# A change to a kernel

A Trainium2 kernel in Tile for eight cores. Each change is traced through the code before it is run; then its result is given, and at the end why.

## The inputs

From the reference program:

~~~python
D_MODEL = 1024
BATCH = 1
SEQ = 256
DEPTH = 2
N_MIXERS = 2
HEAD_DIM = 64
N_HEADS = D_MODEL // HEAD_DIM
MIX_WIDTH = N_HEADS * HEAD_DIM
N_KV_A = max(1, N_HEADS // 8)
N_KV_B = max(1, N_HEADS // 4)
WINDOW = 128
MOBA_BLOCK = 256
MOBA_TOPK = 3
MOBA_Q_CHUNK = 16
ROPE_THETA = 10000.0
NORM_EPS = 1e-5
NEG = -1e30
N_LAYERS_A = (DEPTH + 1) // 2
N_LAYERS_B = DEPTH // 2
IN_A = 2 * MIX_WIDTH + 2 * N_KV_A * HEAD_DIM
IN_B = 2 * MIX_WIDTH + 2 * N_KV_B * HEAD_DIM
kernel_name = "hybrid_swa_sink_moba_gated"
_drawn_inputs = setup_float32
def setup_float32(seed: int = 0) -> dict:
    key = jax.random.key(0)
    ks = jax.random.split(key, 7)
    x = jax.random.normal(ks[0], (BATCH, SEQ, D_MODEL), jnp.float32)
    norm_g = 1.0 + 0.02 * jax.random.normal(ks[1], (DEPTH, D_MODEL), jnp.float32)
    w_in_a = jax.random.normal(ks[2], (N_LAYERS_A, D_MODEL, IN_A), jnp.float32) * D_MODEL ** -0.5
    sinks_a = jax.random.normal(ks[3], (N_LAYERS_A, N_HEADS), jnp.float32)
    w_in_b = jax.random.normal(ks[4], (N_LAYERS_B, D_MODEL, IN_B), jnp.float32) * D_MODEL ** -0.5
    w_out = jax.random.normal(ks[5], (DEPTH, MIX_WIDTH, D_MODEL), jnp.float32) * MIX_WIDTH ** -0.5
    final_g = 1.0 + 0.02 * jax.random.normal(ks[6], (D_MODEL,), jnp.float32)
    return {"x": x, "norm_g": norm_g, "w_in_a": w_in_a, "sinks_a": sinks_a,
            "w_in_b": w_in_b, "w_out": w_out, "final_g": final_g}
def setup_float32(seed=0):
    import zlib
    import numpy as np
    out = dict(_drawn_inputs(seed))
    spreads = {}
    factors = {'norm_g': 8.0, 'sinks_a': 3.151, 'final_g': 2.729}
    for name, (base, spread) in spreads.items():
        noise = np.random.default_rng([zlib.crc32(name.encode()), seed]).standard_normal(out[name].shape)
        drawn = base * np.exp(spread * noise) if base else spread * noise
        out[name] = __import__('jax').numpy.asarray(drawn.astype(out[name].dtype))
    for name, factor in factors.items():
        out[name] = (out[name] * factor).astype(out[name].dtype)
    return out
def setup_inputs():
    return {k: jnp.asarray(v).astype(jnp.bfloat16) for k, v in setup_float32(0).items()}
~~~

## The kernel

This version passes the check below. Lines that stand in the diff are not repeated here, as marked.

~~~python
# ... lines 1 to 5 stand in the diff
AX = mybir.AxisListType
BF = mybir.dt.bfloat16
F32 = mybir.dt.float32
F32R = mybir.dt.float32r
FP16 = mybir.dt.float16
ENG = mybir.EngineType
NEG = -1e30
GROUP = [list(range(8))]
# ... lines 14 to 60 stand in the diff
        tc.manual_schedule(engines={ENG.PE, ENG.Activation, ENG.DVE, ENG.SP}),
    ):
        def T(shape, name, dt=BF):
# ... lines 64 to 312 stand in the diff
~~~

## The check

Each version is built for the chip and then run in the instruction-level simulator with its race detector on. The run must end, and the outputs must be finite and agree with the reference within bounds. A version can fail by a data race, a semaphore race, a deadlock, NaN or inf, wrong values, a read of memory that it has not written, or a refusal by the build. The simulator fills memory that was never written with NaN and refuses most reads of bytes that still belong to an earlier tile. Tile gives a tile its slot at its first write; tiles of one tag take their slots in the order in which the code first writes them, while other ready work may be reordered; a deadlock over slots is found when the kernel is built.

## Change 1, to the kernel above

~~~diff
--- before.py
+++ after.py
@@ -1,5 +1,4 @@
 import numpy as np
-import ml_dtypes
 from concourse import mybir, bass
 ACT = mybir.ActivationFunctionType
 ALU = mybir.AluOpType
@@ -14,47 +13,18 @@
 def input_shard_spec():
     c = ("core_a", "core_b", "hbm")
     return {"w_out": (None, None, c), "sinks_a": (None, c), "final_g": (c,)}
-def _consts():
-    bf = ml_dtypes.bfloat16
-    i = np.arange(128)
-    ident = np.eye(128, dtype=np.float32)
-    causal = np.where(i[None, :] > i[:, None], NEG, 0.0)
-    swa = np.where(i[None, :] <= i[:, None], NEG, 0.0)
-    rot = np.zeros((64, 64), np.float32)
-    for j in range(32):
-        rot[j + 32, j] = -1.0
-        rot[j, j + 32] = 1.0
-    pq = np.zeros((128, 128), np.float32)
-    pq[:64, :64] = rot
-    pq[64:, 64:] = rot
-    ik = np.zeros((128, 128), np.float32)
-    ik[:64, :64] = np.eye(64)
-    ik[:64, 64:] = np.eye(64)
-    pk = np.zeros((128, 128), np.float32)
-    pk[:64, :64] = rot
-    pk[:64, 64:] = rot
-    sel = np.zeros((128, 64), np.float32)
-    sel[64:, :] = np.eye(64)
-    ones = np.ones((128, 128), np.float32)
-    pack = np.concatenate([ident, -ident, causal, swa, ones, sel], axis=1)
-    rpack = np.concatenate([ident, pq, ik, pk, ones / 32], axis=1)
+def _tables():
     pos = np.arange(256, dtype=np.float32)
     inv = np.float32(10000.0) ** (-np.arange(0, 64, 2, dtype=np.float32) / np.float32(64))
     ang = (pos[:, None] * inv[None, :]).astype(np.float32)
     cos, sin = np.cos(ang).T, np.sin(ang).T
-    tab = np.concatenate([np.tile(cos, (4, 1)), np.tile(sin, (4, 1))], axis=1)
-    return pack.astype(bf), rpack.astype(bf), tab.astype(np.float32)
+    return np.concatenate([np.tile(cos, (4, 1)), np.concatenate([sin, -sin, sin, -sin])], axis=1).astype(np.float32)
 def kernel(tc, ins, outs):
     nc = tc.nc
     x, norm_g, w_a, sinks, w_b, w_out, fg = (
         ins[k] for k in ("x", "norm_g", "w_in_a", "sinks_a", "w_in_b", "w_out", "final_g"))
     out = outs[0]
-    c_pack, c_rpack, c_tab = _consts()
-    d_rp = nc.inline_tensor(c_rpack, name="c_rpack")
-    d_pack = nc.inline_tensor(c_pack, name="c_pack")
-    d_tab = nc.inline_tensor(c_tab, name="c_tab")
-    pid_sp = nc.sync.partition_id()
-    pid_act = nc.scalar.partition_id()
+    d_tab = nc.inline_tensor(_tables(), name="c_tab")
     with (
         tc.sbuf_pool(name="sb", bufs=1) as sb,
         tc.psum_pool(name="ps", bufs=1) as ps,
@@ -64,249 +34,381 @@
             return sb.tile(shape, dt, name=name)
         def P(shape, name, tag, dt=F32):
             return ps.tile(shape, dt, name=name, tag=tag)
-        nc.scalar.preload_act_table_set("natural_log_exp_and_others")
-        eps = T([128, 1], "eps", F32)
-        nc.vector.memset(eps[:], 1e-5)
-        def rstd(o, i, name):
-            ln = T(list(i.shape), f"ln_{name}", F32)
-            nc.scalar.activation(out=ln[:], in_=i, func=ACT.Ln, bias=eps[:i.shape[0]])
-            nc.scalar.activation(out=o, in_=ln[:], func=ACT.Exp, scale=-0.5)
-        x_sb = T([128, 2, 1024], "x_sb")
+        def mm(o, a, b, start=False, stop=False):
+            nc.tensor.matmul(o, a, b, start=start, stop=stop, skip_group_check=True)
+        x_sb = [T([128, 1024], f"x_sb{i}") for i in range(2)]
+        nc.sync.dma_start(out=x_sb[0][:], in_=x[0, 0:128, :])
+        nc.scalar.dma_start(out=x_sb[1][:], in_=x[0, 128:256, :])
+        g_rows = T([8, 128], "g_rows")
+        nc.scalar.dma_start(out=g_rows[:], in_=norm_g[0].rearrange("(k p) -> k p", p=128))
+        pid = nc.sync.partition_id()
+        nc.scalar.preload_act_table_set("exp_and_others")
+        wq, wkv, wz = {}, {}, {}
+        offs = {"a": (w_a, 1024, 1152, 1280, 4), "b": (w_b, 1024, 1280, 1536, 2)}
+        for l in "ab":
+            for d, n in ((wq, "q"), (wkv, "kv"), (wz, "z")):
+                d[l] = T([128, 8, 128], f"w{n}_{l}")
+        def load_w(l, which):
+            w, k0, v0, z0, grp = offs[l]
+            r = w[0].rearrange("(k p) c -> p k c", p=128)
+            for n in which:
+                t, c0, c = {"q": (wq[l][:], pid * 128, 128), "k": (wkv[l][:, :, 0:64], (pid // grp) * 64 + k0, 64),
+                            "v": (wkv[l][:, :, 64:128], (pid // grp) * 64 + v0, 64), "z": (wz[l][:], pid * 128 + z0, 128)}[n]
+                nc.sync.dma_start(out=t, in_=r[:, :, bass.ds(c0, c)])
+        load_w("a", "qkv")
+        tab = T([128, 2, 256], "tab", F32)
+        nc.sync.dma_start(out=tab[:], in_=d_tab[:, :].rearrange("p (a t) -> p a t", a=2))
+        sk = T([128, 2], "sk")
+        nc.scalar.dma_start(out=sk[:], in_=sinks[0:1, :].broadcast_to([128, 2]))
+        load_w("a", "z")
+        xs = T([128, 2, 128], "xs")
+        nc.sync.dma_start(out=xs[:], in_=x[0].rearrange("(n p) d -> p n d", p=128)[:, :, bass.ds(pid * 128, 128)])
+        g1 = T([128, 1], "g1")
+        nc.sync.dma_start(out=g1[:], in_=norm_g[1, bass.ds(pid * 128, 128)].rearrange("(p o) -> p o", o=1))
+        wo = [T([128, 8, 128], f"wo{i}") for i in range(2)]
+        nc.sync.dma_start(out=wo[0][:], in_=w_out[0].rearrange("(k p) c -> p k c", p=128))
+        load_w("b", "qkvz")
+        nc.sync.dma_start(out=wo[1][:], in_=w_out[1].rearrange("(k p) c -> p k c", p=128))
+        fgb = T([128, 128], "fgb")
+        nc.sync.dma_start(out=fgb[:], in_=fg[:].rearrange("(o c) -> o c", o=1).broadcast_to([128, 128]))
         ident = T([128, 128], "ident")
-        xr = x[0].rearrange("(n p) d -> p n d", p=128)
-        nc.sync.dma_start(out=x_sb[:, 0, :], in_=xr[:, 0, :])
-        nc.scalar.dma_start(out=ident[:], in_=d_pack[:, 0:128])
-        nc.scalar.dma_start(out=x_sb[:, 1, :], in_=xr[:, 1, :])
-        g0 = T([128, 8], "g0")
-        nc.scalar.dma_start(out=g0[:], in_=norm_g[0].rearrange("(k p) -> p k", p=128))
-        wq, wkv, wz = {}, {}, {}
-        offs = {"a": (128, 1024, 1152, 1280, 4), "b": (128, 1024, 1280, 1536, 2)}
-        def load_w(l, w, e, pid):
-            _, k0, v0, z0, grp = offs[l]
-            wq[l] = T([128, 8, 128], f"wq_{l}")
-            wkv[l] = T([128, 8, 128], f"wkv_{l}")
-            wz[l] = T([128, 8, 128], f"wz_{l}")
-            r = w[0].rearrange("(k p) c -> p k c", p=128)
-            e.dma_start(out=wq[l][:], in_=r[:, :, bass.ds(pid * 128, 128)])
-            e.dma_start(out=wkv[l][:, :, 0:64], in_=r[:, :, bass.ds((pid // grp) * 64 + k0, 64)])
-            e.dma_start(out=wkv[l][:, :, 64:128], in_=r[:, :, bass.ds((pid // grp) * 64 + v0, 64)])
-            e.dma_start(out=wz[l][:], in_=r[:, :, bass.ds(pid * 128 + z0, 128)])
-        load_w("a", w_a, nc.sync, pid_sp)
-        tab = T([128, 2, 256], "tab", F32)
-        nc.scalar.dma_start(out=tab[:], in_=d_tab[:, :].rearrange("p (a t) -> p a t", a=2))
-        rp = T([128, 5, 128], "rp", F32R)
-        rpb = T([128, 5, 128], "rpb")
-        nc.scalar.dma_start(out=rpb[:], in_=d_rp[:, :].rearrange("p (a t) -> p a t", a=5))
-        nc.gpsimd.tensor_copy(rp[:], rpb[:])
-        idr, pq, ik, pk, o32 = (rp[:, i, :] for i in range(5))
-        pack = T([128, 576], "pack")
-        nc.scalar.dma_start(out=pack[:], in_=d_pack[:, 128:704])
-        negid, causal, swa, ones = (pack[:, 128 * i:128 * i + 128] for i in range(4))
-        sel = pack[:, 512:576]
-        sk = T([128, 2], "sk")
-        nc.gpsimd.dma_start(out=sk[:], in_=sinks[0:1, :].broadcast_to([128, 2]))
-        wo = T([128, 2, 8, 128], "wo")
-        xs = T([128, 2, 128], "xs")
-        nc.sync.dma_start(out=xs[:], in_=xr[:, :, bass.ds(pid_sp * 128, 128)])
-        g1 = T([128, 1], "g1")
-        nc.sync.dma_start(out=g1[:], in_=norm_g[1, bass.ds(pid_sp * 128, 128)].rearrange("(p o) -> p o", o=1))
-        nc.sync.dma_start(out=wo[:, 0], in_=w_out[0].rearrange("(k p) c -> p k c", p=128))
-        load_w("b", w_b, nc.sync, pid_sp)
-        nc.sync.dma_start(out=wo[:, 1], in_=w_out[1].rearrange("(k p) c -> p k c", p=128))
-        fgb = T([128, 128], "fgb")
-        nc.gpsimd.dma_start(out=fgb[:], in_=fg[:].rearrange("(o c) -> o c", o=1).broadcast_to([128, 128]))
+        causal = T([128, 128], "causal")
+        swa = T([128, 128], "swa")
+        pat = dict(base=0, pattern=[[-1, 128]], channel_multiplier=1)
+        nc.gpsimd.memset(ident[:], 0.0)
+        nc.gpsimd.affine_select(out=ident[:], in_=ident[:], compare_op=ALU.not_equal, fill=1.0, **pat)
+        nc.gpsimd.memset(causal[:], 0.0)
+        nc.gpsimd.affine_select(out=causal[:], in_=causal[:], compare_op=ALU.is_ge, fill=NEG, **pat)
+        nc.gpsimd.memset(swa[:], NEG)
+        nc.gpsimd.affine_select(out=swa[:], in_=swa[:], compare_op=ALU.is_ge, fill=0.0, **pat)
+        half = T([128, 2], "half", F32)
+        nc.vector.memset(half[:], -0.5)
+        ones = T([128, 1], "ones")
+        nc.vector.memset(ones[:], 1.0)
+        idr = T([128, 128], "idr", F32R)
+        swp = T([128, 128], "swp", F32R)
+        negid = T([128, 128], "negid")
+        nc.vector.tensor_copy(idr[:], ident[:])
+        v4 = lambda t: t[:].rearrange("p (h b c) -> p h b c", h=2, b=2)
+        for b in range(2):
+            nc.vector.tensor_copy(v4(swp)[:, :, b, :], v4(ident)[:, :, 1 - b, :])
+        idk = T([64, 2, 64], "idk", F32R)
+        swk = T([64, 2, 64], "swk", F32R)
+        for t, w in ((idk, idr), (swk, swp)):
+            nc.vector.tensor_copy(t[:], w[0:64, 0:64].unsqueeze(1).broadcast_to([64, 2, 64]))
+        nc.vector.tensor_scalar(out=negid[:], in0=ident[:], scalar1=-1.0, scalar2=None, op0=ALU.mult)
+        def rstd(o, i):
+            nc.vector.tensor_scalar(out=i, in0=i, scalar1=1e-5, scalar2=None, op0=ALU.add)
+            nc.gpsimd.tensor_tensor(out=o, in0=i, in1=half[:, 0:i.shape[1]], op=ALU.pow)
         junk = T([128, 1024], "junk")
         ssx = T([128, 2], "ssx", F32)
         rs = T([128, 2], "rs", F32)
-        rs_hi = T([128, 2], "rs_hi")
-        rs_lo = T([128, 2], "rs_lo")
+        rs_h = T([128, 2, 2], "rs_h", F32R)
         xT = T([128, 8, 256], "xT", F32R)
+        g0 = T([128, 8], "g0")
+        p_g = P([128, 8], "p_g", "F", BF)
+        px = [P([128, 8, 128], f"px{tt}", "RZ"[tt], BF) for tt in range(2)]
+        nc.tensor.transpose(p_g[:], g_rows[:], ident[0:8, 0:8])
         for tt in range(2):
-            px = P([128, 8, 128], f"px{tt}", f"A{tt}", BF)
             for k in range(8):
-                nc.tensor.transpose(px[:, k, :], x_sb[:, tt, 128 * k:128 * k + 128], ident[:])
-            nc.vector.tensor_tensor(out=xT[:, :, 128 * tt:128 * tt + 128], in0=px[:],
+                nc.tensor.transpose(px[tt][:, k, :], x_sb[tt][:, 128 * k:128 * k + 128], ident[:])
+            nc.scalar.activation(out=junk[:], in_=x_sb[tt][:], func=ACT.Square, scale=1.0 / 32,
+                                 accum_out=ssx[:, tt:tt + 1])
+        nc.vector.tensor_copy(g0[:], p_g[:])
+        for tt in range(2):
+            nc.vector.tensor_tensor(out=xT[:, :, 128 * tt:128 * tt + 128], in0=px[tt][:],
                                     in1=g0[:].unsqueeze(2).broadcast_to([128, 8, 128]), op=ALU.mult)
-            nc.scalar.activation(out=junk[:], in_=x_sb[:, tt, :], func=ACT.Square, scale=1.0 / 32,
-                                 accum_out=ssx[:, tt:tt + 1])
-        rstd(rs[:], ssx[:], "x")
-        nc.vector.tensor_copy(rs_hi[:], rs[:])
-        nc.vector.tensor_tensor(out=rs_lo[:], in0=rs[:], in1=rs_hi[:], op=ALU.subtract)
-        p_rs = P([128, 256], "p_rs", "B0")
-        for tt in range(2):
-            for i, r in enumerate((rs_hi, rs_lo)):
-                nc.tensor.matmul(p_rs[:, 128 * tt:128 * tt + 128], r[:, tt:tt + 1].broadcast_to([128, 128]), ident[:],
-                                 start=(i == 0), stop=(i == 1))
-        rsb = T([128, 256], "rsb", F32)
-        nc.vector.tensor_copy(rsb[:], p_rs[:])
-        wr = {}
-        for n, w, e in (("q", wq["a"], nc.scalar), ("kv", wkv["a"], nc.vector), ("z", wz["a"], nc.scalar)):
-            wr[n] = T([128, 8, 128], f"wr_{n}", F32R)
-            (e.copy if e is nc.scalar else e.tensor_copy)(wr[n][:], w[:])
-        wq["a"], wkv["a"], wz["a"] = wr["q"], wr["kv"], wr["z"]
-        def layer(l, hT, rsb):
-            tabr = T([128, 2, 256], f"tabr_{l}", F32)
+        sk8 = T([128, 2], "sk8")
+        nc.vector.tensor_scalar(out=sk8[:], in0=sk[:], scalar1=8.0, scalar2=None, op0=ALU.mult)
+        rstd(rs[:], ssx[:])
+        nc.vector.tensor_copy(rs_h[:, 0], rs[:])
+        nc.vector.tensor_tensor(out=rs_h[:, 1], in0=rs[:], in1=rs_h[:, 0], op=ALU.subtract)
+        def masks(l):
+            s = P([128, 2, 512], f"p_s_{l}", "S")
+            t = P([128, 2, 512], f"p_t_{l}", "T")
+            for h in range(2):
+                mm(s[:, h, 0:128], ident[:], causal[:], start=True)
+                mm(s[:, h, 258:386], ident[:], causal[:])
+                if l == "a":
+                    mm(s[:, h, 130:258], ident[:], swa[:])
+                    mm(s[:, h, 128:129], ident[:], sk8[:, h:h + 1])
+                    mm(s[:, h, 386:387], ident[:], sk8[:, h:h + 1])
+                mm(t[:, h, 0:128], causal[:], ident[:], start=True)
+                mm(t[:, h, 256:384], causal[:], ident[:])
+                if l == "a":
+                    mm(t[:, h, 128:256], swa[:], ident[:])
+            return s, t
+        class Layer:
+            def __init__(self, l):
+                self.l = l
+                self.S, self.T = masks(l)
+                self.qk = P([128, 2, 256], f"p_qk_{l}", "A0")
+                self.t12 = [T([128, 2, 2, 128], f"t12_{l}{tt}", F32R) for tt in range(2)]
+                self.vt = T([128, 256], f"vt_{l}", FP16)
+                self.qks = [T([128, 2, 128], f"qk_{l}{tt}", F32R) for tt in range(2)]
+                self.v = [T([128, 64], f"v_{l}{tt}", FP16) for tt in range(2)]
+                self.zs = T([128, 256], f"zs_{l}", F32)
+                self.gz = T([128, 256], f"gz_{l}", F32)
+                self.m = [T([128, 2], f"m_{l}{tt}") for tt in range(2)]
+                self.og = [T([128, 128], f"og_{l}{tt}", FP16) for tt in range(2)]
+            def cols(self, tt):
+                return slice(128 * tt, 128 * tt + 128)
+            def t_mul(self, tt, tab):
+                c = self.cols(tt)
+                for j in range(2):
+                    nc.vector.tensor_tensor(out=self.t12[tt][:, j], in0=self.qk[:, :, c],
+                                            in1=tab[:, j:j + 1, c].broadcast_to([128, 2, 128]), op=ALU.mult)
+            def v_mul(self, tt, rsb):
+                c = self.cols(tt)
+                nc.vector.tensor_tensor(out=self.vt[64:128, c], in0=self.qk[64:128, 1, c], in1=rsb[64:128],
+                                        op=ALU.mult)
+            def rope(self, tt):
+                if tt == 0:
+                    self.r = P([128, 2, 256], f"p_r_{self.l}", "R")
+                r, t = self.r, self.t12[tt]
+                c = self.cols(tt)
+                mm(r[:, 0, c], idr[:], t[:, 0, 0], start=(tt == 0))
+                mm(r[:, 0, c], swp[:], t[:, 1, 0])
+                for j, w in enumerate((idk, swk)):
+                    mm(r[:, 1, c], w[:].rearrange("p a b -> p (a b)"), t[0:64, j, 1],
+                       stop=(j == 1))
+            def v_tr(self, tt):
+                mm(self.S[:, tt, 400:464], self.vt[64:128, self.cols(tt)], ident[64:128, 64:128], stop=True)
+            def v_ev(self, tt):
+                nc.scalar.copy(self.v[tt][:], self.S[:, tt, 400:464])
+            def scores(self, tt):
+                for h in range(2):
+                    d = slice(64 * h, 64 * h + 64)
+                    q = self.qks[tt][d, 0, :]
+                    if tt == 0:
+                        mm(self.S[:, h, 0:128], q, self.qks[0][d, 1, :], stop=True)
+                    else:
+                        for b in range(2):
+                            mm(self.S[:, h, 130 + 128 * b:258 + 128 * b], q, self.qks[b][d, 1, :], stop=True)
+                for h in range(2):
+                    d = slice(64 * h, 64 * h + 64)
+                    q = self.qks[tt][d, 0, :]
+                    for b in range(tt + 1):
+                        mm(self.T[:, h, 128 * (tt + b):128 * (tt + b) + 128], self.qks[b][d, 1, :], q)
+            def max(self, tt):
+                n = 128 * (tt + 1) + (self.l == "a")
+                c = 130 * tt
+                nc.vector.tensor_reduce(out=self.m[tt][:], in_=self.S[:, :, c:c + n], axis=AX.X, op=ALU.max)
+            def sub_max(self, tt):
+                for h in range(2):
+                    w = self.m[tt][:, h:h + 1].broadcast_to([128, 128])
+                    if tt == 0:
+                        mm(self.T[:, h, 0:128], w, negid[:], stop=True)
+                    else:
+                        mm(self.T[:, h, 128:384], w, negid[:].unsqueeze(1).broadcast_to([128, 2, 128]), stop=True)
+            def sink_exp(self, tt):
+                e = T([128, 2], f"e{tt}", F32)
+                self.e = T([128, 2], f"eb{tt}")
+                nc.vector.tensor_tensor(out=e[:], in0=sk8[:], in1=self.m[tt][:], op=ALU.subtract)
+                nc.scalar.activation(out=self.e[:], in_=e[:], func=ACT.Exp, scale=0.125)
+            def exp(self, tt):
+                self.p = T([128, 2, 128 * (tt + 1)], f"pT_{self.l}{tt}")
+                nc.scalar.activation(out=self.p[:], in_=self.T[:, :, 128 * tt:128 * (2 * tt + 1)], func=ACT.Exp,
+                                     scale=0.125)
+            def z_ev(self, rsb):
+                for t, r in rsb:
+                    nc.vector.scalar_tensor_tensor(out=self.zs[:, t], in0=self.z[:, t], scalar=0.5, in1=r,
+                                                   op0=ALU.mult, op1=ALU.mult)
+                th = T([128, 256], f"th_{self.l}", F32)
+                nc.scalar.activation(out=th[:], in_=self.zs[:], func=ACT.Tanh)
+                nc.vector.scalar_tensor_tensor(out=self.gz[:], in0=th[:], scalar=1.0, in1=self.zs[:], op0=ALU.add,
+                                               op1=ALU.mult)
+            def pv(self, tt):
+                if tt == 0:
+                    self.o = P([128, 512], f"p_o_{self.l}", "Z")
+                p, o = self.p, self.o
+                den = self.S[:, 0, 480 + 2 * tt:482 + 2 * tt]
+                if self.l == "a":
+                    mm(den, ident[:], self.e[:])
+                for h in range(2):
+                    for b in range(tt + 1):
+                        mm(den[:, h:h + 1], p[:, h, 128 * b:128 * b + 128], ones[:], stop=(b == tt))
+                rf = T([128, 2], f"rf_{self.l}{tt}", FP16)
+                with nc.allow_low_precision("1/den is in (0, 1]; og is fp16 too"):
+                    nc.vector.reciprocal(rf[:], den)
+                for h in range(2):
+                    d = slice(64 * h, 64 * h + 64)
+                    for b in range(tt + 1):
+                        mm(o[d, self.cols(tt)], self.v[b][:], p[:, h, 128 * b:128 * b + 128],
+                           start=(b == 0 and tt == 0), stop=(b == tt))
+                u = T([128, 128], f"u_{self.l}{tt}", F32)
+                nc.vector.tensor_tensor(out=u[:], in0=o[:, self.cols(tt)], in1=self.gz[:, self.cols(tt)], op=ALU.mult)
+                c = slice(256 + 128 * tt, 384 + 128 * tt)
+                for h in range(2):
+                    mm(o[64 * h:64 * h + 64, c], rf[:, h:h + 1].broadcast_to([128, 64]), ident[:], stop=True)
+                nc.vector.tensor_tensor(out=self.og[tt][:], in0=u[:], in1=o[:, c], op=ALU.mult)
+        oa = [T([128, 8, 128], f"oa{i}", FP16) for i in range(2)]
+        ha = [T([128, 8, 128], f"ha{i}", FP16) for i in range(2)]
+        sa = [T([128, 8, 1], f"sa{i}", F32) for i in range(2)]
+        ob = [T([128, 8, 128], f"ob{i}", FP16) for i in range(2)]
+        fa = [T([128, 8, 130], f"fa{i}") for i in range(2)]
+        with tc.collective(replica_groups=GROUP, shared_outs=[t[:] for g in (oa, ha, sa, ob, fa) for t in g],
+                           sems=10) as cc:
+            sems = iter(cc.sems)
+            def send(dst, src):
+                s = next(sems)
+                i = cc.remote_dma_broadcast_einops(dst, src, remote_sem=s, repeat="R p f -> S p R f")
+                return lambda: cc.wait_inc(s, i, acquire=[dst])
+            A = Layer("a")
+            p_rs = P([128, 256], "p_rs", "F")
+            for tt in range(2):
+                for i in range(2):
+                    mm(p_rs[:, 128 * tt:128 * tt + 128], rs_h[:, i, tt:tt + 1].broadcast_to([128, 128]), idr[:],
+                       start=(i == 0 and tt == 0), stop=(i == 1))
+            wr = {n: T([128, 8, 128], f"wr_{n}", F32R) for n in ("q", "kv", "z")}
+            nc.scalar.copy(wr["q"][:, 0:4], wq["a"][:, 0:4])
+            nc.scalar.copy(wr["q"][:, 4:8], wq["a"][:, 4:8])
+            rsb = T([128, 256], "rsb", F32)
+            nc.scalar.copy(rsb[:], p_rs[:])
+            nc.vector.tensor_copy(wr["kv"][:, :, 0:64], wkv["a"][:, :, 0:64])
+            nc.vector.tensor_copy(wr["kv"][:, :, 64:128], wkv["a"][:, :, 64:128])
+            tabr = T([128, 2, 256], "tabr", F32)
             nc.vector.tensor_tensor(out=tabr[:], in0=tab[:], in1=rsb[:].unsqueeze(1).broadcast_to([128, 2, 256]),
                                     op=ALU.mult)
-            p_qk = P([128, 2, 256], f"p_qk_{l}", "A0")
-            for i, w in enumerate((wq[l], wkv[l])):
+            for i, n in enumerate(("q", "kv")):
                 for k in range(8):
-                    nc.tensor.matmul(p_qk[:, i, :], w[:, k, :], hT[:, k, :], start=(k == 0), stop=(k == 7))
-            p_z = P([128, 256], f"p_z_{l}", "A1")
+                    mm(A.qk[:, i, :], wr[n][:, k, :], xT[:, k, :], start=(k == 0 and i == 0), stop=(k == 7))
+            A.t_mul(0, tabr)
+            A.v_mul(0, rsb[:, 0:128])
+            A.rope(0)
+            A.v_tr(0)
+            nc.scalar.copy(A.qks[0][:], A.r[:, :, 0:128])
+            A.t_mul(1, tabr)
+            A.v_mul(1, rsb[:, 128:256])
+            nc.scalar.copy(wr["z"][:, 0:4], wz["a"][:, 0:4])
+            nc.vector.tensor_copy(wr["z"][:, 4:8], wz["a"][:, 4:8])
+            A.scores(0)
+            A.rope(1)
+            A.v_tr(1)
+            nc.scalar.copy(A.qks[1][:], A.r[:, :, 128:256])
+            A.max(0)
+            A.sub_max(0)
+            A.sink_exp(0)
+            A.exp(0)
+            A.v_ev(0)
+            A.scores(1)
+            A.z = P([128, 256], "p_z_a", "A0")
             for k in range(8):
-                nc.tensor.matmul(p_z[:], wz[l][:, k, :], hT[:, k, :], start=(k == 0), stop=(k == 7))
-            t12 = T([128, 2, 2, 256], f"t12_{l}", F32R)
-            for j in range(2):
-                nc.vector.tensor_tensor(out=t12[:, j], in0=p_qk[:],
-                                        in1=tabr[:, j:j + 1, :].broadcast_to([128, 2, 256]), op=ALU.mult)
-            vt = T([128, 256], f"vt_{l}", FP16)
-            nc.vector.tensor_tensor(out=vt[64:128], in0=p_qk[64:128, 1, :], in1=rsb[64:128], op=ALU.mult)
-            zs = T([128, 256], f"zs_{l}", F32)
-            nc.vector.tensor_tensor(out=zs[:], in0=p_z[:], in1=rsb[:], op=ALU.mult)
-            p_s = P([128, 2, 512], f"p_s_{l}", "S")
-            p_t = P([128, 2, 512], f"p_t_{l}", "ST")
-            sink = l == "a"
-            for h in range(2):
-                mm = lambda o, a, b, **kw: nc.tensor.matmul(o, a, b, skip_group_check=True, **kw)
-                mm(p_s[:, h, 0:128], ident[:], causal, start=True, stop=False)
-                mm(p_s[:, h, 258:386], ident[:], causal, start=False, stop=False)
-                if sink:
-                    mm(p_s[:, h, 130:258], ident[:], swa, start=False, stop=False)
-                    mm(p_s[:, h, 128:129], ident[:], sk8[:, h:h + 1], start=False, stop=False)
-                    mm(p_s[:, h, 386:387], ident[:], sk8[:, h:h + 1], start=False, stop=False)
-                mm(p_t[:, h, 0:128], causal, ident[:], start=True, stop=False)
-                mm(p_t[:, h, 256:384], causal, ident[:], start=False, stop=False)
-                if sink:
-                    mm(p_t[:, h, 128:256], swa, ident[:], start=False, stop=False)
-            p_r = P([128, 2, 256], f"p_r_{l}", "A0")
-            for i, (a, b) in enumerate(((idr, pq), (ik, pk))):
-                nc.tensor.matmul(p_r[:, i, :], a, t12[:, 0, i, :], start=True, stop=False)
-                nc.tensor.matmul(p_r[:, i, :], b, t12[:, 1, i, :], start=False, stop=True)
-            p_v = P([128, 2, 64], f"p_v_{l}", "B0")
-            for st in range(2):
-                nc.tensor.matmul(p_v[:, st, :], vt[64:128, 128 * st:128 * st + 128], sel[64:128], start=True, stop=True)
-            qk = T([128, 2, 256], f"qk_{l}", F32R)
-            nc.scalar.copy(qk[:], p_r[:])
-            v_sb = T([128, 2, 64], f"v_{l}", FP16)
-            nc.vector.tensor_copy(v_sb[:], p_v[:])
-            for h in range(2):
-                d = slice(64 * h, 64 * h + 64)
-                mm(p_s[:, h, 0:128], qk[d, 0, 0:128], qk[d, 1, 0:128], start=False, stop=False)
-                mm(p_s[:, h, 130:386], qk[d, 0, 128:256], qk[d, 1, 0:256], start=False, stop=True)
-            for h in range(2):
-                d = slice(64 * h, 64 * h + 64)
-                mm(p_t[:, h, 0:256], qk[d, 1, 0:128], qk[d, 0, 0:256], start=False, stop=False)
-                mm(p_t[:, h, 256:384], qk[d, 1, 128:256], qk[d, 0, 128:256], start=False, stop=False)
-            ez = T([128, 256], f"ez_{l}", F32)
-            zc = T([128, 256], f"zc_{l}", F32)
-            nc.gpsimd.tensor_scalar(out=zc[:], in0=zs[:], scalar1=-60.0, scalar2=None, op0=ALU.max)
-            nc.scalar.activation(out=ez[:], in_=zc[:], func=ACT.Exp, scale=-1.0)
-            m = T([128, 2, 2], f"m_{l}")
-            n1 = 129 if sink else 128
-            n2 = 257 if sink else 256
-            nc.vector.tensor_reduce(out=m[:, 0, :], in_=p_s[:, :, 0:n1], axis=AX.X, op=ALU.max)
-            nc.vector.tensor_reduce(out=m[:, 1, :], in_=p_s[:, :, 130:130 + n2], axis=AX.X, op=ALU.max)
-            for h in range(2):
-                mm(p_t[:, h, 0:128], m[:, 0, h:h + 1].broadcast_to([128, 128]), negid, start=False, stop=False)
-                mm(p_t[:, h, 128:384], m[:, 1, h:h + 1].broadcast_to([128, 128]),
-                   negid.unsqueeze(1).broadcast_to([128, 2, 128]), start=False, stop=True)
-            if sink:
-                e4 = T([128, 2, 2], "e4", F32)
-                e4b = T([128, 2, 2], "e4b")
-                nc.vector.tensor_tensor(out=e4[:], in0=sk8[:].unsqueeze(1).broadcast_to([128, 2, 2]), in1=m[:],
-                                        op=ALU.subtract)
-                nc.scalar.activation(out=e4b[:], in_=e4[:], func=ACT.Exp, scale=0.125)
-            pT = T([128, 2, 384], f"pT_{l}")
-            nc.scalar.activation(out=pT[:], in_=p_t[:, :, 0:384], func=ACT.Exp, scale=0.125)
-            p_o = P([128, 512], f"p_o_{l}", "A1")
-            for h in range(2):
-                d = slice(64 * h, 64 * h + 64)
-                mm(p_o[d, 256:512], ones[:, 0:64], pT[:, h, 0:256], start=True, stop=False)
-                mm(p_o[d, 384:512], ones[:, 0:64], pT[:, h, 256:384], start=False, stop=False)
-                if sink:
-                    for tt in range(2):
-                        mm(p_o[d, 256 + 128 * tt:384 + 128 * tt], e4b[:, tt, h:h + 1].broadcast_to([128, 64]), ident[:],
-                           start=False, stop=False)
-                mm(p_o[d, 0:256], v_sb[:, 0, :], pT[:, h, 0:256], start=False, stop=False)
-                mm(p_o[d, 128:256], v_sb[:, 1, :], pT[:, h, 256:384], start=False, stop=True)
-            u = T([128, 256], f"u_{l}", F32)
-            nc.vector.scalar_tensor_tensor(out=u[:], in0=ez[:], scalar=1.0, in1=p_o[:, 256:512], op0=ALU.add,
-                                           op1=ALU.mult)
-            nc.scalar.activation(out=u[:], in_=u[:], func=ACT.Ln)
-            nc.scalar.activation(out=u[:], in_=u[:], func=ACT.Exp, scale=-1.0)
-            nc.vector.tensor_tensor(out=u[:], in0=u[:], in1=zs[:], op=ALU.mult)
-            og = T([128, 256], f"og_{l}", FP16)
-            nc.vector.tensor_tensor(out=og[:], in0=p_o[:, 0:256], in1=u[:], op=ALU.mult)
-            return og
-        sk8 = T([128, 2], "sk8")
-        nc.vector.tensor_scalar(out=sk8[:], in0=sk[:], scalar1=8.0, scalar2=None, op0=ALU.mult)
-        o_all = T([128, 8, 256], "o_all", FP16)
-        h_all = T([128, 8, 256], "h_all", FP16)
-        ss_all = T([8, 256], "ss_all", F32R)
-        o2_all = T([128, 8, 256], "o2_all", FP16)
-        f_all = T([128, 8, 260], "f_all")
-        with tc.collective(replica_groups=GROUP, shared_outs=[o_all[:], h_all[:], ss_all[:], o2_all[:], f_all[:]],
-                           sems=5) as cc:
-            og = layer("a", xT, rsb)
-            i = cc.remote_dma_broadcast_einops(o_all[:], og[:], remote_sem=cc.sems[0], repeat="R p f -> S p R f")
-            cc.wait_inc(cc.sems[0], i, acquire=[o_all[:]])
+                mm(A.z[:], wr["z"][:, k, :], xT[:, k, :], start=(k == 0), stop=(k == 7))
+            A.max(1)
+            A.z_ev([(slice(0, 256), rsb[:])])
+            A.sub_max(1)
+            A.pv(0)
+            wait_o = [send(oa[0][:], A.og[0][:])]
+            A.sink_exp(1)
+            A.exp(1)
+            A.v_ev(1)
+            A.pv(1)
+            wait_o.append(send(oa[1][:], A.og[1][:]))
             p_h = P([128, 256], "p_h", "A0")
             for tt in range(2):
-                nc.tensor.matmul(p_h[:, 128 * tt:128 * tt + 128], xs[:, tt, :], ident[:], start=(tt == 0), stop=False,
-                                 skip_group_check=True)
-            for r in range(8):
-                nc.tensor.matmul(p_h[:], wo[:, 0, r, :], o_all[:, r, :], start=False, stop=(r == 7),
-                                 skip_group_check=True)
-            hg = T([128, 256], "hg", FP16)
-            nc.vector.tensor_scalar(out=hg[:], in0=p_h[:], scalar1=g1[:], scalar2=None, op0=ALU.mult)
-            sq = T([128, 256], "sq", F32R)
-            nc.scalar.activation(out=sq[:], in_=p_h[:], func=ACT.Square)
-            i = cc.remote_dma_broadcast_einops(h_all[:], hg[:], remote_sem=cc.sems[1], repeat="R p f -> S p R f")
-            p_ss = P([128, 256], "p_ss", "B0")
-            nc.tensor.matmul(p_ss[:], o32, sq[:], start=True, stop=True)
-            ssr = T([1, 256], "ssr", F32R)
-            nc.vector.tensor_copy(ssr[:], p_ss[0:1, :])
-            i2 = cc.remote_dma_broadcast_einops(ss_all[:], ssr[:], remote_sem=cc.sems[2], repeat="R p f -> S (R p) f")
-            cc.wait_inc(cc.sems[1], i, acquire=[h_all[:]])
-            cc.wait_inc(cc.sems[2], i2, acquire=[ss_all[:]])
+                mm(p_h[:, 128 * tt:128 * tt + 128], xs[:, tt, :], ident[:], start=(tt == 0))
             p_f = P([128, 2, 128], "p_f", "F")
             for tt in range(2):
-                nc.tensor.matmul(p_f[:, tt, :], ident[:], xs[:, tt, :], start=(tt == 0), stop=False,
-                                 skip_group_check=True)
+                mm(p_f[:, tt, :], ident[:], xs[:, tt, :], start=(tt == 0))
+            p_ss = P([128, 4], "p_ss", "R")
+            hg = [T([128, 128], f"hg{i}", FP16) for i in range(2)]
+            wait_h, wait_s = [], []
+            sq = [T([128, 128], f"sq{i}", F32R) for i in range(2)]
+            o32 = T([128, 2], "o32", F32R)
+            nc.vector.tensor_scalar(out=o32[:], in0=ident[:, 0:2], scalar1=0.0, scalar2=1.0 / 1024, op0=ALU.mult,
+                                    op1=ALU.add)
+            ssc = [T([128, 1], f"ssc{i}", F32) for i in range(2)]
+            for tt in range(2):
+                c = slice(128 * tt, 128 * tt + 128)
+                wait_o[tt]()
                 for r in range(8):
-                    nc.tensor.matmul(p_f[:, tt, :], o_all[:, r, 128 * tt:128 * tt + 128], wo[:, 0, r, :], start=False,
-                                     stop=False, skip_group_check=True)
-            p_sb = P([128, 256], "p_sb", "B0")
-            nc.tensor.matmul(p_sb[:], o32[0:8, :], ss_all[:], start=True, stop=True)
-            rsb2 = T([128, 256], "rsb2", F32)
-            rstd(rsb2[:], p_sb[:], "h")
-            og2 = layer("b", h_all, rsb2)
-            i = cc.remote_dma_broadcast_einops(o2_all[:], og2[:], remote_sem=cc.sems[3], repeat="R p f -> S p R f")
-            cc.wait_inc(cc.sems[3], i, acquire=[o2_all[:]])
+                    mm(p_h[:, c], wo[0][:, r, :], oa[tt][:, r, :], stop=(r == 7))
+                nc.vector.tensor_scalar(out=hg[tt][:], in0=p_h[:, c], scalar1=g1[:], scalar2=None, op0=ALU.mult)
+                nc.scalar.activation(out=sq[tt][:], in_=p_h[:, c], func=ACT.Square)
+                wait_h.append(send(ha[tt][:], hg[tt][:]))
+                mm(p_ss[:, 2 * tt:2 * tt + 2], sq[tt][:], o32[:], start=(tt == 0), stop=True)
+                nc.vector.tensor_copy(ssc[tt][:], p_ss[:, 2 * tt:2 * tt + 1])
+                wait_s.append(send(sa[tt][:], ssc[tt][:]))
+            B = Layer("b")
             for tt in range(2):
                 for r in range(8):
-                    nc.tensor.matmul(p_f[:, tt, :], o2_all[:, r, 128 * tt:128 * tt + 128], wo[:, 1, r, :], start=False,
-                                     stop=(r == 7 and tt == 1), skip_group_check=True)
-            pay = T([128, 260], "pay")
-            ssp = pay[:, 256:260].bitcast(F32)
-            nc.vector.tensor_tensor(out=pay[:, 0:256].rearrange("p (a c) -> p a c", a=2), in0=p_f[:],
-                                    in1=fgb[:].unsqueeze(1).broadcast_to([128, 2, 128]), op=ALU.mult)
-            for tt in range(2):
+                    mm(p_f[:, tt, :], oa[tt][:, r, :], wo[0][:, r, :])
+            B.z = P([128, 256], "p_z_b", "Z")
+            rs2 = T([128, 2], "rs2", F32)
+            rs2r = T([128, 2], "rs2r", F32R)
+            def proj(tt):
+                c = B.cols(tt)
+                for k in range(8):
+                    mm(B.qk[:, 0, c], wq["b"][:, k, :], ha[tt][:, k, :], start=(k == 0 and tt == 0), stop=(k == 7))
+                for k in range(8):
+                    mm(B.qk[:, 1, c], wkv["b"][:, k, :], ha[tt][:, k, :], stop=(k == 7))
+            def zproj(tt):
+                c = B.cols(tt)
+                for k in range(8):
+                    mm(B.z[:, c], wz["b"][:, k, :], ha[tt][:, k, :], start=(k == 0 and tt == 0), stop=(k == 7))
+            rsp = [B.T[:, tt, 384:512] for tt in range(2)]
+            def stat(tt):
+                ss = T([128, 1], f"ss2{tt}", F32)
+                nc.vector.tensor_reduce(out=ss[:], in_=sa[tt][:, :, 0], axis=AX.X, op=ALU.add)
+                rstd(rs2r[:, tt:tt + 1], ss[:])
+                mm(rsp[tt], rs2r[:, tt:tt + 1].broadcast_to([128, 128]), idr[:], stop=True)
+            def qk_ev(tt):
+                nc.vector.tensor_tensor(out=B.qks[tt][:], in0=B.r[:, :, B.cols(tt)],
+                                        in1=rsp[tt].unsqueeze(1).broadcast_to([128, 2, 128]), op=ALU.mult)
+            for tt in range(2):
+                wait_h[tt]()
+                wait_s[tt]()
+            proj(0)
+            stat(0)
+            B.t_mul(0, tab)
+            proj(1)
+            B.rope(0)
+            B.v_mul(0, rsp[0])
+            stat(1)
+            zproj(0)
+            B.v_tr(0)
+            qk_ev(0)
+            B.t_mul(1, tab)
+            B.scores(0)
+            B.rope(1)
+            zproj(1)
+            B.max(0)
+            B.v_mul(1, rsp[1])
+            qk_ev(1)
+            B.sub_max(0)
+            B.exp(0)
+            B.v_ev(0)
+            B.v_tr(1)
+            B.scores(1)
+            B.z_ev([(slice(0, 128), rsp[0]), (slice(128, 256), rsp[1])])
+            B.max(1)
+            B.sub_max(1)
+            B.pv(0)
+            wait_b = [send(ob[0][:], B.og[0][:])]
+            B.exp(1)
+            B.v_ev(1)
+            B.pv(1)
+            wait_b.append(send(ob[1][:], B.og[1][:]))
+            pay = [T([128, 130], f"pay{i}") for i in range(2)]
+            wait_f = []
+            for tt in range(2):
+                wait_b[tt]()
+                for r in range(8):
+                    mm(p_f[:, tt, :], ob[tt][:, r, :], wo[1][:, r, :], stop=(r == 7))
+                nc.vector.tensor_tensor(out=pay[tt][:, 0:128], in0=p_f[:, tt, :], in1=fgb[:], op=ALU.mult)
                 nc.scalar.activation(out=junk[:, 0:128], in_=p_f[:, tt, :], func=ACT.Square, scale=1.0 / 32,
-                                     accum_out=ssp[:, tt:tt + 1])
-            i = cc.remote_dma_broadcast_einops(f_all[:].bitcast(F32), pay[:].bitcast(F32), remote_sem=cc.sems[4], repeat="R p f -> S p R f")
-            cc.wait_inc(cc.sems[4], i, acquire=[f_all[:]])
+                                     accum_out=pay[tt][:, 128:130].bitcast(F32))
+                wait_f.append(send(fa[tt][:].bitcast(F32), pay[tt][:].bitcast(F32)))
+            for tt in range(2):
+                wait_f[tt]()
+        res = [T([128, 8, 128], f"res{i}") for i in range(2)]
         ssf = T([128, 2], "ssf", F32)
-        fss = f_all[:].bitcast(F32)
-        nc.vector.tensor_reduce(out=ssf[:], in_=fss[:, :, 128:130].rearrange("p r t -> p t r"), axis=AX.X, op=ALU.add)
         rsf = T([128, 2], "rsf", F32)
-        rstd(rsf[:], ssf[:], "f")
-        res = T([128, 2, 8, 128], "res")
-        outr = out[0].rearrange("(n p) d -> p n d", p=128)
         for tt in range(2):
-            src = f_all[:, :, 128 * tt:128 * tt + 128]
-            if tt == 0:
-                nc.vector.tensor_scalar(out=res[:, tt], in0=src, scalar1=rsf[:, tt:tt + 1], scalar2=None, op0=ALU.mult)
-            else:
-                nc.scalar.mul(res[:, tt], src, rsf[:, tt:tt + 1])
-            (nc.sync if tt == 0 else nc.scalar).dma_start(out=outr[:, tt, :], in_=res[:, tt].rearrange("p r c -> p (r c)"))
+            nc.vector.tensor_reduce(out=ssf[:, tt:tt + 1], in_=fa[tt][:].bitcast(F32)[:, :, 64], axis=AX.X, op=ALU.add)
+            rstd(rsf[:, tt:tt + 1], ssf[:, tt:tt + 1])
+            nc.vector.tensor_scalar(out=res[tt][:], in0=fa[tt][:, :, 0:128], scalar1=rsf[:, tt:tt + 1], scalar2=None,
+                                    op0=ALU.mult)
+            (nc.sync if tt == 0 else nc.scalar).dma_start(out=out[0, 128 * tt:128 * tt + 128, :],
+                                                          in_=res[tt][:].rearrange("p r c -> p (r c)"))
~~~

### Trace

1. Hunks in diff order.
   - Constants: the host packs go. `_tables()` keeps cos and a signed sin. `pid` is on SP only.
   - Loads: `x_sb` and `wo` are split in two; `g_rows` [8,128] replaces the strided `g0` load.
   - Masks come from `affine_select`; `idr, swp, idk, swk, negid` are made on VectorE.
   - `rstd` becomes an add plus a GpSimd `pow`.
   - PSUM tags become A0, S, T, R, Z, F.
   - `Layer` splits attention by token half; the S and T banks also carry v, denominators and `rsp`.
   - Collectives: ten sends, `sems=10`, deferred waits.
   - Layer b takes its norm factor from `rsp`, a slice of `B.T`.
   - The tail is split by half.

2. PSUM space. A0, R, Z and F take one bank each (the largest tile is 512 fp32, or 8·128 bf16 = 2048 bytes). S and T take two each. The sum is 8, which fits exactly.

3. Can slot order deadlock?
   - A0: `p_qk_a`, `p_z_a`, `p_h`, `p_qk_b`. `A.v_mul(1,...)` precedes the first `A.z` write, `A.z_ev` precedes `p_h`, and `sq` precedes `proj(0)`.
   - R: `px0`, `p_r_a`, `p_ss`, `p_r_b`; each last reader comes earlier in the code.
   - Z: `px1`, `p_o_a`, `p_z_b`, `p_o_b`. `zproj(1)` and `B.z_ev` both precede `B.pv(0)`.
   - F: `p_g`, `p_rs`, `p_f`. S and T: `masks("b")` comes after `A.pv(1)` and `A.exp(1)`.
   No cycle appears.

4. Masks. The selector value is p − j. `ident` fills 1 where it is 0; `causal` fills NEG where j > p; `swa` keeps NEG where j <= p and fills 0 elsewhere. These equal the removed numpy arrays.

5. Does the rope sign survive? The sin rows are +sin for 0..31 and −sin for 32..63. `swp` swaps the halves, so output row j gets −x[j+32]·sin and row j+32 gets x[j]·sin. That is the old `rot`. `idk` and `swk` copy the 64 k rows to both head halves, from `t[0:64, j, 1]`.

6. Written bits in S. `causal, start=True` clears the bank over all 128 partitions. Columns 128, 130:258, 258:386, 386, 400:464 and 480:484 then either overwrite first or add onto a mask. In layer b, 130:258 has no mask, so the score overwrites. `max(1)` reads 130:387 for a and 130:386 for b, all written. The denominators of the two halves use columns 480:482 and 482:484. The Trainium skill's rule that a matmul without the first flag overwrites where the bit is clear closes this.

7. Written bits in T, R and Z. T holds 0:128, 128:256 and 256:384; `exp(1)` reads 128:384. `rsp` uses 384:512 of bank `tt`, cleared by `masks`. `p_r` starts once at `tt == 0`. In `pv`, each h starts its own 64 partitions, two quadrants, so the heads do not clear each other; the `rf` columns 256:512 overwrite.

8. Attention order in layer a. `sink_exp(0)`, `exp(0)`, `v_ev(0)` and `z_ev` precede `pv(0)`; `self.e` and `self.p` are rebound only after it. The gate is (tanh(z/2)+1)·z/2, which is z·sigmoid(z). Values hold.

9. Norms. Square with 1/32 gives the mean; +1e-5 then power −0.5. `half[:, 0:i.shape[1]]` is 2 or 1 wide, matching. The GpSimd operands are all SBUF. `p_rs` sums high and low parts; its second column half finds clear bits and overwrites. `p_ss` has 2 columns per half, and `o32` is 1/1024 everywhere. The Trainium skill does not say whether a step-0 float32r stationary operand is restricted.

10. Semaphores. The sends are oa 2, sa 2, ha 2, ob 2, fa 2: ten, one per semaphore. Every wait follows its own send, for example both `wait_h` and `wait_s` after the loop that sends them. `og`, `hg`, `ssc` and `pay` are separate per half and not rewritten. No core puts two sends on one semaphore.

11. Payload. `pay` is 130 bf16 = 260 bytes; `128:130` starts at byte 256, 4-byte aligned, and is fp32 index 64, which the tail reads as `[:, :, 64]`.

12. VectorE operands in layer a. `t_mul`: `qk` PSUM, `tabr` SBUF. `v_mul`: `qk` PSUM, `rsb` SBUF. `z_ev`: `z` PSUM, `rsb[:]` SBUF. `pv`: `o` with `gz`, then `u` with `o`; one PSUM input each. Legal.

13. The same methods in layer b take `rsp = [B.T[:, tt, 384:512] for tt in range(2)]`, and `self.T` comes from `P(...)`, so `rsp` is PSUM. No copy to SBUF stands between.
   - `B.v_mul(0, rsp[0])`: `in0=self.qk[64:128, 1, c]` is PSUM and `in1=rsb[64:128]` is PSUM.
   - `qk_ev(0)`: `in0=B.r[:, :, B.cols(tt)]` is PSUM and `in1=rsp[tt]...` is PSUM.
   - `B.z_ev([(slice(0, 128), rsp[0]), ...])`: `in0=self.z[:, t]` is PSUM and `in1=r` is PSUM.
   Half 1 repeats all three. The Trainium skill's PSUM page says a VectorE instruction may take at most one tensor input from PSUM, and that with two the second reads as zeros without an error on the chip. The exceptions it names, pointer scalars and the match-value pairs, do not cover these: `rsp` is a 128-column tensor. The removed code had `rstd(rsb2[:], p_sb[:], "h")`, which left the factor in SBUF.

14. Consequence if the build let it through with chip behaviour: `vt`, `qks` and `zs` of layer b become 0, scores become masks only, denominators stay at least 1, and layer b adds 0. That is finite but wrong, not NaN.

15. Remaining places. The tail reads `fa` after `wait_f`; `rsf` is written per half before `res`. `pid` is used only on SP DMAs. Nothing further is found.

16. Weighing. Slots, written bits, semaphores and arithmetic close. The two-PSUM-input operands of `v_mul`, `qk_ev` and `z_ev` in layer b are certain on every schedule. They break an operand rule, so the expected first failure is a refusal by the build at the first of them, `B.v_mul(0, rsp[0])`; wrong values are the second possibility. A checker that does not enforce the rule would leave a pass.

Verdict before the run: the build refuses it (chance of passing: 23 in 100).

### Result

The version was refused by the build.

~~~text
AssertionError: tensor_tensor: in0 and in1 cannot both be in PSUM; an instruction reads at most one non-scalar input from PSUM (copy one to SBUF first)
~~~

## Trying a fix

Step 13 found this fault. The message's `tensor_tensor` with `in0` and `in1` both in PSUM is first reached at `B.v_mul(0, rsp[0])`; `qk_ev` and `B.z_ev` repeat the slip. One SBUF copy per half, made in `stat`, cures all of them.

~~~diff
--- before.py
+++ after.py
@@ -348,10 +348,11 @@
                 for k in range(8):
                     mm(B.z[:, c], wz["b"][:, k, :], ha[tt][:, k, :], start=(k == 0 and tt == 0), stop=(k == 7))
-            rsp = [B.T[:, tt, 384:512] for tt in range(2)]
+            rsp = [T([128, 128], f"rsp{tt}", F32)[:] for tt in range(2)]
             def stat(tt):
                 ss = T([128, 1], f"ss2{tt}", F32)
                 nc.vector.tensor_reduce(out=ss[:], in_=sa[tt][:, :, 0], axis=AX.X, op=ALU.add)
                 rstd(rs2r[:, tt:tt + 1], ss[:])
-                mm(rsp[tt], rs2r[:, tt:tt + 1].broadcast_to([128, 128]), idr[:], stop=True)
+                mm(B.T[:, tt, 384:512], rs2r[:, tt:tt + 1].broadcast_to([128, 128]), idr[:], stop=True)
+                nc.vector.tensor_copy(rsp[tt], B.T[:, tt, 384:512])
             def qk_ev(tt):
                 nc.vector.tensor_tensor(out=B.qks[tt][:], in0=B.r[:, :, B.cols(tt)],
~~~

`v_mul`, `qk_ev` and `z_ev` now take one PSUM and one SBUF operand in both halves. The two tiles add 1024 bytes per partition. Each copy waits only for the matmul before it, and every reader comes later in the code, so no cycle arises; the PSUM sum stays 8 banks. The remaining risk is a fault in layer b, its slots or its sends that the early refusal hid, which leaves a pass likely but not certain. Chance of passing: 82 in 100.

The patched version failed with a data race.

~~~text
concourse.bass_interp.WorkerRaceCondition: Worker process crashed during simulation: 1 (exit code 1), 2 (exit code 1), 3 (exit code 1), 4 (exit code 1), 5 (exit code 1), 6 (exit code 1), 7 (exit code 1), 8 (exit code 1)
Worker 1 raised bass_rust.PsumBankConflict: PSUM bank conflict (core 0): PE WRITE(p_s_a_217) and the earlier PE WRITE(p_s_a_217) both use PSUM bank 3, partitions 0-31, and nothing orders them: the earlier instruction is PE instruction #92 and engine PE is only synchronized with PE instructions through #90. PSUM collision: two Tensor Engine matmuls from different row tiles (stationary operands at SBUF partitions 64 and 0, tiling mode 64x128) write the same PSUM bank quadrant (partitions 0-127 and 0-127) without ordering. The PE array runs different row tiles of one tiling mode concurrently; on  [cut]
[cut]
~~~

### A second try, on top of the first

The first fault is gone; the build passes and a second one that it hid shows. Bank 3 belongs to `p_s_a`. `A.v_tr(0)` writes `S[:, 0, 400:464]` from `vt[64:128]`, a 64-row tile at partition 64. The next matmul, in `A.scores(0)`, writes bank half 0 from `qks[0][0:64]`, the tile at partition 0. It waits for `A.qks[0]`, hence for `rope(0)`, likely PE #90, but not for `v_tr(0)`, likely #92. The change set this off by moving v from `p_v` into S. Bank half 1 has only 125 columns after 387, too few for both v blocks. A contraction over all 128 partitions makes `v_tr` no row tile; rows 0:64 must then be written and finite, so `v_mul` fills them with scaled k, and `ident[:, 64:128]` multiplies them by 0. Both halves and layers share these methods. The message is cut after "concurrently; on".

~~~diff
--- before.py
+++ after.py
@@ -161,5 +161,5 @@
             def v_mul(self, tt, rsb):
                 c = self.cols(tt)
-                nc.vector.tensor_tensor(out=self.vt[64:128, c], in0=self.qk[64:128, 1, c], in1=rsb[64:128],
+                nc.vector.tensor_tensor(out=self.vt[:, c], in0=self.qk[:, 1, c], in1=rsb,
                                         op=ALU.mult)
             def rope(self, tt):
@@ -174,5 +174,5 @@
                        stop=(j == 1))
             def v_tr(self, tt):
-                mm(self.S[:, tt, 400:464], self.vt[64:128, self.cols(tt)], ident[64:128, 64:128], stop=True)
+                mm(self.S[:, tt, 400:464], self.vt[:, self.cols(tt)], ident[:, 64:128], stop=True)
             def v_ev(self, tt):
                 nc.scalar.copy(self.v[tt][:], self.S[:, tt, 400:464])
~~~

`v_tr` becomes a full-array matmul, like the masks that already share S with the 64-row scores. The scores keep head 0 in one bank and head 1 in the other, so no bank of S or T mixes row tiles. The values of v are unchanged, and no tile or bank is added. Layer b and the ten sends have not yet been simulated to the end, so another hidden fault is the main risk. Chance of passing: 80 in 100.

The patched version passed the check.

The run confirms that both faults are gone: each VectorE product has at most one PSUM tensor input, and `v_tr` runs over the full array; it was not run on a chip. The patch cures both faults. It gives up reading the norm factor directly from PSUM, and `v_mul` also processes the k rows. Nothing else needed mending. The message gives the numbers 90 and 92; that they stand for the end of `rope(0)` and for `v_tr(0)` rests on a count.

## Why change 1 failed

The deciding rule is the limit of one PSUM tensor input for a VectorE instruction. Before the change, `rstd(rsb2[:], p_sb[:], "h")` left layer b's factor in SBUF, and layer a's `rsb` still is an SBUF tile.

The early refusal hid a second fault. Two matmuls that run in different row tiles of one tiling mode may not write the same PSUM bank and quadrant without ordering. The chip then raises a collision error or gives silently wrong sums. Within one tile, Tile adds nothing between two TensorE accesses to one bank beyond queue order.

Head 0 of `scores` contracts over partitions 0 to 63, and the changed `v_tr(0)` contracted over 64 to 127 into the same bank. The old kernel kept v in its own tile `p_v`, tag B0, away from the scores in `p_s`. `v_tr(1)` did not clash in this way: its bank takes head 1 of the scores, which also starts at partition 64.

On a chip. The build refuses this version, so no program exists and nothing reaches a chip.

The trace in hindsight. The forecast of a refusal was right. Step 13 decided it by tracing `rsp` to `P(...)` and pairing it with `qk`, `B.r` and `z`; step 12 had shown that layer a stays legal on this rule.

The trace missed the second fault. Steps 6 and 7 followed the written bits of S and T by column, but did not ask which rows of the array each matmul used, and step 15 ended with nothing further found. Comparing the contraction partitions of `v_tr` and `scores` in bank 0 of S would have shown it in layer a.

The eight banks, the ten sends, the column ranges such as 130:387 and byte 256 of `pay` all recount. Step 14's zeros were not run.

Step 9 left open whether a step-0 float32r stationary operand is restricted. The patched version keeps `rs2r[:, tt:tt + 1].broadcast_to([128, 128])`, so the check accepts it.

To carry over. When a helper that multiplies a PSUM tile by a passed-in factor is reused, check for each call which memory the factor lives in. When a factor becomes a slice of a matmul output, it or the other PSUM tensor needs a copy to SBUF before a VectorE instruction takes both as tensor inputs. When matmuls are packed into a shared bank, compare their contraction partitions as well as their columns: different row tiles of one tiling mode need separate banks or quadrants, an ordering, or a change after which they are no longer such a pair, such as the same start partition or a full-height contraction.
